# A change to a kernel

A Trainium2 kernel in raw Bass. Each change is traced through the code before it is run; then its result is given, and at the end why.

## The inputs

From the reference program:

~~~python
D_MODEL = 1024
BATCH = 1
SEQ = 256
DEPTH = 1
D_MIX = 512
N_BRANCH = 3
GLA_HEADS = 4
GLA_DK = 64
GLA_DV = 128
GLA_RANK = 16
GLA_TAU = 16.0
GLA_CHUNK = 64
POOL_WINDOWS = (2, 4, 8, 16)
POOL_GROUPS = 4
POOL_GC = D_MIX // POOL_GROUPS
MOBA_HEADS = 8
MOBA_DH = D_MIX // MOBA_HEADS
MOBA_BLOCK = 256
MOBA_TOPK = 3
MOBA_QBLOCK = 128
D_FF = -(-8 * D_MODEL // (3 * 256)) * 256
EPS = 1e-6
NEG = -1e30
IN_SIZES = (GLA_HEADS * GLA_DK, GLA_HEADS * GLA_DK, GLA_HEADS * GLA_DV, GLA_RANK,
            GLA_HEADS * GLA_DV, D_MIX, D_MIX, D_MIX, D_MIX, N_BRANCH * D_MODEL)
D_IN = sum(IN_SIZES)
D_FF_2 = 2816
HEAD_DIM = 64
NSA_HEADS = 8
NSA_KV_GROUPS = 2
NSA_HPG = NSA_HEADS // NSA_KV_GROUPS
CMP_BLOCK = 32
CMP_STRIDE = 16
CMP_HIDDEN = 256
SEL_BLOCK = 64
SEL_TOP_N = 16
SEL_Q_BLOCK = 64
WINDOW = 512
WIN_Q_BLOCK = 128
FOX_HEADS = 8
FOX_Q_BLOCK = 128
MEM_LEN = 256
MEM_HEADS = 4
MEM_HEAD_DIM = D_MODEL // MEM_HEADS
NUM_BUCKETS = 32
MAX_DISTANCE = 128
RMS_EPS = 1e-6
def setup_inputs(seed=0):
    out = dict(first_inputs(seed))
    for name, value in second_inputs(seed + 1).items():
        if name != "x":
            out[name + "_2"] = value
    return out
def setup_inputs(seed=0):
    import zlib
    import numpy as np
    out = dict(_drawn_inputs(seed))
    spreads = {}
    factors = {'gla_b_g': 2.933,
     'ffn1_norm_2': 8.0,
     'mix_norm_2': 8.0,
     'cmp_pos_k_2': 8.0,
     'cmp_pos_v_2': 3.42,
     'mem_q_norm_2': 8.0,
     'mem_kv_norm_2': 8.0,
     'ffn2_norm_2': 23.991,
     'final_norm_2': 8.378}
    for name, (base, spread) in spreads.items():
        noise = np.random.default_rng([zlib.crc32(name.encode()), seed]).standard_normal(out[name].shape)
        drawn = base * np.exp(spread * noise) if base else spread * noise
        out[name] = __import__('jax').numpy.asarray(drawn.astype(out[name].dtype))
    for name, factor in factors.items():
        out[name] = (out[name] * factor).astype(out[name].dtype)
    return out
~~~

## The kernel

This version passes the check below. Parts that the changes do not touch are left out, as marked.

~~~python
import itertools
from contextlib import ExitStack
import numpy as np
import concourse.bass as bass
from concourse import mybir
F32 = mybir.dt.float32
F32R = mybir.dt.float32r
U8 = mybir.dt.uint8
ALU = mybir.AluOpType
ACT = mybir.ActivationFunctionType
AX = mybir.AxisListType.X
NEG = -1e30
EPS = 1e-6
T = 256
D = 1024
FF = 2816
UNIT = 1024
NRAW = 4
# ... lines 19 to 21 left out
AHEAD = 2
# ... lines 23 to 72 left out
def unit_plan():
    units, chunks, at, held = [], {}, 0, []
    for name, weight, cols, rows in weight_chunks():
        n = len(cols) * (2 if isinstance(weight, tuple) else 1)
        kt = min(rows // 128, max(1, UNIT // n))
# ... lines 78 to 90 left out
C_ID, C_CM, C_INV, C_ROW, C_RST = 0, 128, 512, 576, 577
C_ALL = 577 + 256
def constants():
# ... lines 94 to 107 left out
    parts = []
# ... lines 109 to 113 left out
    alibi = np.concatenate(parts, 1)
    hot = np.zeros((33, 512), f)
# ... lines 116 to 126 left out
N_COLS = sum(w for _, w in COLS.values())
# ... lines 128 to 130 left out
        self.sem, self.n, self.value = sem, 0, {}
    def did(self, *key):
        self.n += 1
        if Signal.counting:
            self.value[key] = self.n
        assert self.value[key] == self.n, (self.sem.name, key)
        return self.sem, 1
    def at(self, *key):
        return self.sem, self.value.get(key, 0) if Signal.counting else self.value[key]
class Landing:
    def __init__(self, sem, times=1):
        self.sem, self.times = sem, times
    def at(self):
        return self.sem, 16 * self.times
# ... lines 145 to 147 left out
    def wait_ge(self, sem, value):
        if self.seen.get(sem.name, 0) < value:
            self.seen[sem.name] = value
            self.e.wait_ge(sem, value)
# ... lines 152 to 157 left out
class Banks:
# ... lines 159 to 163 left out
    def take(self, ring, *key):
        first, n = (0, 4) if ring == "big" else (4, 4)
# ... lines 166 to 170 left out
    def tile(self, *key):
        return self.tiles[self.where.get(key, (4, 1))[0]]
    def first(self, *key):
# ... lines 174 to 182 left out
    def out(self, *key):
        b, n = self.where.get(key, (4, 0))
        return self.sem_out[b], n
    def emptied(self, *key):
        return self.sem_out[self.where.get(key, (4, 0))[0]], 1
class Split:
    def __init__(self, hi, lo, first, ready, second=None, both=None):
        self.hi, self.lo, self.first, self.ready, self.second, self.both = hi, lo, first, ready, second, both
    def of(self, f, n):
        hi, lo, first = self.second if self.second and f >= 4 else (self.hi, self.lo, self.first)
        return hi[:, first + f:first + f + n, :], lo[:, first + f:first + f + n, :]
    def h(self, k):
        return self.of(k, 1)[0][:, 0, :]
    def l(self, k):
# ... lines 197 to 203 stand in the diff
            **{f"cq{h}": ("b", "n5") for h in range(4)}}
for _n in range(6):
    PRODUCTS[f"gt{_n}"] = ("a", "n0")
for _n in range(4):
    PRODUCTS[f"gg{_n}"] = ("a", "n3")
for _n in range(2):
    for _name, _of in (("br0", "gla"), ("br1", "pool"), ("br2", "yc"), ("wo", "mixed"), ("up1", "ofox"), ("up0", "onsa"),
                       ("mo", "y"), ("co", "co"), ("f0dn", "f0"), ("f1dn", "f1"), ("f2dn", "f2")):
        PRODUCTS[f"{_name}{_n}"] = ("a", _of)
for _n in range(NCH):
    for _name, _of in (("f0", "n1"), ("f1", "n2"), ("f2", "n6")):
# ... lines 215 to 221 stand in the diff
    STEPS[f"first{_i}"], STEPS[f"second{_i}"] = 2, 3 if _i == 5 else 4
for _i in range(3):
    for _n in range(NCH):
        STEPS[f"turn{_i}_{_n}"] = 5
THEN = {"fox": ("sel", 0), "sel": ("win", 2)}
def order(chunks, n_units):
# ... lines 228 to 232 left out
    def tick():
        for name in list(left):
            yield "step", name, 0, 0
            left[name] -= 1
            n, ahead = THEN.get(name, (None, 0))
# ... lines 238 to 247 left out
    def do(name):
        yield "do", name, 0, 0
    def product(name, mid={}, end_first=False, ahead=0, open_end=False, lead=AHEAD):
        for j, u in enumerate(chunks[name]):
            yield from split_to(u + lead)
            if j in mid:
                yield from mid[j]()
            yield "unit", name, j, u
            if end_first and u == chunks[name][-1]:
                yield "end", name, 0, 0
            yield from tick()
            if u == chunks[name][-1]:
                yield from split_to(u + ahead)
        if not end_first and not open_end:
            yield "end", name, 0, 0
    def at_once(name):
        def mid():
            spawn(name)
            yield from tick()
        return mid
    def ffn(i, first=0):
# ... lines 269 to 275 stand in the diff
            yield from split_to(u + AHEAD)
# ... lines 277 to 287 stand in the diff
    yield from do("first_unit")
    split[0] = 1
    yield from do("load_x0")
# ... lines 291 to 293 left out
    mid = {1: "quarter0_2", 3: "squares0_0", 4: "squares0_1"}
# ... lines 295 to 312 left out
        yield from product(name, ahead=AHEAD + 1 if name in ("gr", "mv") else 0, lead=AHEAD + 1 if name == "pu" else AHEAD)
# ... lines 314 to 364 left out
    yield from drain("fox")
# ... lines 366 to 369 left out
    yield from product("up00")
    spawn("y_first")
# ... lines 372 to 382 stand in the diff
    yield from do("row3")
    yield from woven(("f2gu0", "f2gu1"), {1: at_once("second6")}, {"f2gu0": "turn2_0", "f2gu1": "turn2_1"})
    yield from ffn(2, 2)
    yield from product("f2dn0", {10: drain})
# ... lines 387 to 390 left out
def build(nc, io):
    with ExitStack() as ctx:
        def sem(name):
            return ctx.enter_context(nc.semaphore(name))
# ... lines 395 to 408 left out
        hT = fix.new("hT", [128, 2, 8, T], F32R)
        hT_hi, hT_lo = hT[:, 0], hT[:, 1]
        raw = [fix.new(f"raw{i}", [128, UNIT]) for i in range(NRAW)]
        fix.off += (hT.manual_sbuf_range[0] - fix.off) % 512
        whi, wlo = ({}, {}), ({}, {})
# ... lines 414 to 418 left out
        cst = fix.new("cst", [128, C_ALL])
        cols = fix.new("cols", [128, N_COLS])
        row = fix.new("row", [128, D])
# ... lines 422 to 431 left out
        ident = cst[:, C_ID:C_ID + 128]
# ... lines 433 to 438 left out
        gv, gr = m1.new("gv", [128, 2, 512]), m1.new("gr", [128, 2, 512])
        mq, mk = m1.new("mq", [128, 4, T]), m1.new("mk", [128, 4, T])
        mv = m1.new("mv", [128, 2, 512])
        pu = m1.new("pu", [128, 4, 16 + T])
        gqk_off = m1.off
        gqk = m1.new("gqk", [128, 4, T])
# ... lines 445 to 449 left out
        msk = m1.new("msk", [128, 8, 128], U8)
        wg2 = m1.new("wg2", [128, 256], off=acc_off + 5120)
        wpl = m1.new("wpl", [128, 4, 128])
        g1T = m1.new("g1T", [128, 256], off=acc_off + 4096)
        gnw = m1.new("gnw", [128, 128])
# ... lines 455 to 458 left out
        memT = m1.new("memT", [128, 8, T], off=r2 + 16384)
# ... lines 460 to 468 left out
        alibi = m1.new("alibi", [128, 8 * 384], off=r2 + 16384)
# ... lines 470 to 526 left out
        hot = m2.new("hot", [128, 512], off=onsa.manual_sbuf_range[0])
# ... lines 528 to 572 left out
        psum = ctx.enter_context(nc.psum_tensor("ps", [128, 8, 512], F32))
        banks = [psum[:, i, :] for i in range(8)]
        ps = Banks(banks, [sem(f"bank{i}_full") for i in range(8)], [sem(f"bank{i}_out") for i in range(8)])
        s_raw = [sem(f"weights_landed{i}") for i in range(NRAW)]
        s_out = sem("output_stored")
        signals = []
        def signal(name):
            signals.append(Signal(sem(name)))
            return signals[-1]
        w_hi, w_lo, used = signal("weights_upper"), signal("weights_lower"), signal("unit_multiplied")
        x_hi, x_lo, x_new = signal("features_upper"), signal("features_lower"), signal("x_updated")
        squared, sums, root_v, root = signal("squares"), signal("sums_of_squares"), signal("root_var"), signal("root")
        polish, diag_v, wide_r = signal("root_polish"), signal("root_diagonal"), signal("root_across")
        ones_set, expo_set, warm = signal("ones_set"), signal("exponent_set"), signal("first_table")
        gated = signal("gates_mixed")
# ... lines 588 to 593 stand in the diff
        peak, expd, recip = signal("row_peaks"), signal("row_exponentials"), signal("row_reciprocals")
        normed = signal("rows_normalised")
        fox_g = signal("fox_biases")
        fox_a, fox_v, nsa_v, nsa_a = (signal(n) for n in ("fox_activations", "fox_decay", "nsa_small", "nsa_gelu"))
        tbl_v, kv_v, mem_v, mem_a = (signal(n) for n in ("table_row", "kv_scaled", "mem_small", "mem_exponentials"))
# ... lines 599 to 608 stand in the diff
        units, chunks, _ = unit_plan()
        plan = list(order(chunks, len(units)))
        ends = {name: chunks[name][-1] for name in chunks}
        loaded = {u: PRODUCTS[name][0] != "a" for name in chunks for u in chunks[name]}
        def slot(ws, u):
            return ws[loaded[u]][u % NSPL]
        class Norm:
# ... lines 616 to 619 left out
            def wide(self, p=128, n=2):
                return split_tokens(self.rT[0:p, :].unsqueeze(1).to_broadcast([p, n, T]))
        def on_bank(tag):
            return lambda k: ps.out("x", tag, k // 2)
# ... lines 624 to 630 stand in the diff
        parts["pool"] = Split(br_hi, br_lo, 4, on_bank("pool"))
        parts["yc"] = Split(yc_hi, yc_lo, 0, lambda k: ps.out("moba", "values", 1))
        parts["mixed"] = Split(hT_hi, hT_lo, 4, on_bank("mixed"), (br_hi, br_lo, 0))
# ... lines 634 to 639 left out
        norms = [Norm(i, f"n{i}", memx if i == 4 else x) for i in range(7)]
# ... lines 641 to 647 left out
            return {0: 2, 4: 4, 5: 2}.get(i, 3)
        def before_root(i):
            return {4: 2}.get(i, 0)
# ... lines 651 to 656 stand in the diff
                yield from ()
            return task
        def later(work, n=1):
            def task():
                for _ in range(n):
                    yield
                work()
            return task
        def score_pairs(name, qb):
            lower, upper = ((0, 2, 4, 6), (1, 3, 5, 7)) if name in ("moba", "fox") else ((0, 1, 2, 3), (4, 5, 6, 7))
# ... lines 667 to 705 left out
        def tensor(q):
# ... lines 707 to 710 left out
            def unit(name, j, u):
                kind, of = PRODUCTS[name]
                xs, ids = parts[of], chunks[name]
# ... lines 714 to 725 stand in the diff
                if u == 0:
                    for k in range(kt):
                        q.wait_ge(*x_hi.at("n0", "feature", k))
                        q.wait_ge(*w_hi.at(u, k))
# ... lines 730 to 732 left out
                        q.wait_ge(*xs.ready(k))
# ... lines 734 to 736 left out
                        q.wait_ge(*w_lo.at(u, k))
# ... lines 738 to 740 left out
                    r.then_inc(*used.did(u))
                    return
                if u == 1:
                    q.wait_ge(*xs.ready(kt - 1))
                    for k in range(kt):
                        q.wait_ge(*w_hi.at(u, k))
# ... lines 747 to 799 left out
                elif kind == "d":
                    for f in range(n // 128):
                        o, c = out[f], slice(128 * f, 128 * f + 128)
                        for k in range(kt):
                            e.matmul(o[:, :], hi[:, k, c], xs.hl(k0 + k), start=first and k == 0, stop=False,
# ... lines 805 to 810 stand in the diff
                        e.matmul(o, hi[:, k, :], in_turn(xs.h(k)), start=k == 0, stop=False)
                        e.matmul(o, lo[:, k, :], in_turn(xs.h(k)), start=False, stop=False)
                        r = e.matmul(o, hi[:, k, :], in_turn(xs.l(k)), start=False, stop=k == kt - 1)
                if name != "f2dn1" or j < len(ids) - 2:
                    r.then_inc(*used.did(u))
            def last_units(j, last, u, kt, n, k0, out, xs):
# ... lines 817 to 828 left out
                if j == last:
# ... lines 830 to 832 left out
                    rest = ps.take("big", "last_columns")
                    q.wait_ge(*ps.empty("last_columns"))
                    of(u - 1, k0 - kt, 1, 256, n, rest[:, 0:256], True).then_inc(*used.did(u - 1))
# ... lines 836 to 852 left out
            def across(i):
# ... lines 854 to 856 left out
                q.wait_ge(*ps.empty("across", i))
                for t in range(2):
                    r = e.matmul(s[:, 128 * t:128 * t + 128], ones[:, :], diag[:, t, :], start=True, stop=True)
                r.then_inc(*ps.filled("across", i))
            def rest(i):
                for _ in range(gaps(i)):
                    yield
                if i != 5:
                    across(i)
            def gla():
# ... lines 867 to 875 stand in the diff
                    yield
                for pr in range(2):
# ... lines 878 to 948 left out
            def together(name, score, value, ready, values_ready):
# ... lines 950 to 958 left out
                def values(qb):
# ... lines 960 to 964 left out
                    for f in range(4):
                        for k in range(qb + 1):
                            for half_ in range(2):
                                h = 2 * f + half_
                                r = e.matmul(s[64 * half_:64 * half_ + 64, 128 * f:128 * f + 128], value(h, k),
                                             PTs[qb][:, h * (qb + 1) + k, :], start=f == 0 and k == 0, stop=k == qb,
# ... lines 971 to 979 stand in the diff
                if name == "moba":
                    yield
# ... lines 982 to 1005 left out
            def fox():
# ... lines 1007 to 1124 left out
            def gf_tokens():
# ... lines 1126 to 1165 left out
            def first(i):
# ... lines 1167 to 1176 left out
            def y_half(n):
                turned("y", 4 * n, 4, lambda t: y2[:, t, 512 * n:512 * n + 512], lambda t: gated.at("y", 0, n, t))
            def new(i, n):
                half(i, n)
            run(q, unit=unit,
                do={"begin": begin,
                    **{f"new{i}_{n}": lambda i=i, n=n: new(i, n) for i in (1, 2) for n in range(2)}},
                tasks={"gla": gla, "pool": pool, "moba": moba, "fox": fox, "cmp": cmp, "sel": lambda: selected(0, "sel"),
                       "win": lambda: selected(1, "win"), "rel": rel_bias,
# ... lines 1186 to 1192 stand in the diff
        def scalar(q):
            e = q.e
            def split(u):
                if u >= NSPL:
# ... lines 1197 to 1203 stand in the diff
                    if tag in given:
                        p2 = given[tag][0][:, f:f + 2, :]
                        q.wait_ge(*given[tag][1][f // 2].at())
                    else:
                        p2 = ps.tile("x", tag, f // 2)[:, :].rearrange("p (i t) -> p i t", i=2)
                        q.wait_ge(*ps.full("x", tag, f // 2))
                        if tag == "co":
                            p2, hi = in_order(ps.tile("x", tag, f // 2)[:, :]), split_tokens(hi)
                    if scale is None:
                        e.activation(hi, p2, ACT.Copy).then_inc(*x_hi.did(tag, f // 2))
                    else:
                        if tag != "n0":
                            q.wait_ge(*land["cols"].at())
                        e.activation(hi[:, 0, :], p2[:, 0, :], ACT.Identity, scale=weight_of(tag, scale, f))
                        e.activation(hi[:, 1, :], p2[:, 1, :], ACT.Identity,
                                     scale=weight_of(tag, scale, f + 1)).then_inc(*x_hi.did(tag, f // 2))
            def first_unit():
                hi, _ = parts["n0"].of(0, 2)
                q.wait_ge(*land["xT0"].at())
                for k in range(2):
                    e.activation(hi[:, k, :], xT[:, k, :], ACT.Identity, scale=xT_at[:, k:k + 1]).then_inc(*x_hi.did("n0", "feature", k))
# ... lines 1225 to 1227 left out
                    else:
                        q.wait_ge(*land["raw0"].at())
                    e.activation(slot(whi, 0)[:, w], raw[0][:, w], ACT.Copy).then_inc(*w_hi.did(0, c))
            def half(i, n):
                upper(norms[i].dst, 4 * n, 4, norms[i].name)
            def square(out, in_, accum, *key, scale=1.0):
                if squared.n:
                    q.wait_ge(squared.sem, squared.n)
# ... lines 1236 to 1240 left out
            def rows_out(name, out):
                m = norm_of(name)
                for t in range(2):
                    o = out[:, t, :]
                    q.wait_ge(*used.at(ends[name]))
# ... lines 1246 to 1251 stand in the diff
                    q.wait_ge(*used.at(ends[name]))
                    q.wait_ge(*root.at(m.i))
                    e.activation(out[:, t, :], ps.tile(name, t)[:, :], ACT.Sigmoid,
                                 scale=m.r[:, t:t + 1]).then_inc(*ps.emptied(name, t))
# ... lines 1256 to 1258 left out
            def out_gr():
                for t in range(2):
                    q.wait_ge(*used.at(ends["gr"]))
                    q.wait_ge(*root.at(0))
                    e.activation(gr[:, t, :], ps.tile("gr", t)[:, :], ACT.Silu,
                                 scale=norms[0].r[:, t:t + 1]).then_inc(*ps.emptied("gr", t))
            def out_rms(i, name, n):
                ss = small("all", 4, "rms", i, "ss")
                for t in range(2):
                    q.wait_ge(*used.at(ends[name]))
# ... lines 1269 to 1423 left out
            def gf_tokens():
                yield
                q.wait_ge(*ps.full("gf_tokens"))
                e.activation(gf[:, :, :], ps.tile("gf_tokens")[:, 0:64].rearrange("p (t c) -> p t c", t=2),
                             ACT.Sigmoid).then_inc(*ps.emptied("gf_tokens"))
            def back(i):
# ... lines 1430 to 1437 left out
                s, mx, total = ps.tile("mem", "scores", h), small("m2", 2, "mem", "peak", h), small("m2", 2, "mem", "sums", h)
# ... lines 1439 to 1447 left out
                e.activation(PT_hi[:, h, :, :], ps.tile("mem", "turned", h)[:, :].rearrange("p (i t) -> p i t", i=4),
                             ACT.Copy).then_inc(*mem_a.did("upper", h))
                yield
                upper("co", 2 * h, 2)
            def first(i):
# ... lines 1453 to 1484 left out
            def standard_deviation(t):
                q.wait_ge(*squared.at("end", 1, 2 * t))
                q.wait_ge(*end_v.at("mean", t))
                e.activation(small("end", 1, "deviation", t), es[:, 2 + 2 * t:3 + 2 * t], ACT.Sqrt, scale=1.0 / D,
                             bias=small("end", 1, "mean", t)).then_inc(*end_a.did("deviation", t))
            def end_first():
# ... lines 1491 to 1495 left out
            def end():
# ... lines 1497 to 1501 left out
                for t in range(2):
                    q.wait_ge(*end_v.at("root", t))
                    q.wait_ge(*end_v.at("first", t))
                    q.wait_ge(*used.at(chunks["f2dn1"][-3]))
                    e.activation(xe[:, t, 0:512], xrow[:, t, :], ACT.Identity,
# ... lines 1507 to 1513 stand in the diff
            for n in range(4):
                ended[f"gg{n}"] = lambda n=n: sigmoids(f"gg{n}", gg[:, :, 512 * n:512 * n + 512])
# ... lines 1516 to 1525 left out
            run(q, split=split, end=ended,
                do={"begin": begin, "first_unit": first_unit,
                    **{f"quarter0_{n}": lambda n=n: upper("n0", 2 * n, 2, norms[0].name) for n in range(1, 4)},
                    **{f"squares0_{n}": lambda n=n: squares0(n) for n in range(2)}, **{f"back{i}": lambda i=i: back(i) for i in range(4)},
                    **{f"new{i}_{n}": lambda i=i, n=n: new(i, n) for i in (1, 2) for n in range(2)},
                    "end": end},
# ... lines 1532 to 1538 stand in the diff
            e = q.e
# ... lines 1540 to 1547 stand in the diff
                          else ps.tile("x", tag, f // 2)[:, :].rearrange("p (i t) -> p i t", i=2))
                    hi, lo = parts[tag].of(f, 2)
                    if tag == "co":
                        p2, hi, lo = in_order(ps.tile("x", tag, f // 2)[:, :]), split_tokens(hi), split_tokens(lo)
                    q.wait_ge(*x_hi.at(tag, f // 2))
                    if scale is None:
                        r = e.tensor_tensor(lo, p2, hi.bitcast(F32), ALU.subtract)
                    else:
                        for i in range(2):
                            r = e.scalar_tensor_tensor(
                                out=lo[:, i, :], in0=p2[:, i, :], scalar=weight_of(tag, scale, f + i),
                                in1=hi[:, i, :].bitcast(F32), op0=ALU.mult, op1=ALU.subtract)
                    r.then_inc(*(x_lo.did(tag, f // 2) if tag in given else ps.emptied("x", tag, f // 2)))
            def first_unit():
                hi, lo = parts["n0"].of(0, 2)
                for k in range(2):
                    q.wait_ge(*x_hi.at("n0", "feature", k))
                    e.scalar_tensor_tensor(out=lo[:, k, :], in0=xT[:, k, :], scalar=xT_at[:, k:k + 1], in1=hi[:, k, :].bitcast(F32),
                                           op0=ALU.mult, op1=ALU.subtract).then_inc(*(x_lo.did("n0", 0) if k else x_lo.did("n0", "first")))
                    c, w = pieces(0)[k]
                    q.wait_ge(*w_hi.at(0, c))
                    e.tensor_tensor(slot(wlo, 0)[:, w], raw[0][:, w], slot(whi, 0)[:, w].bitcast(F32),
                                    ALU.subtract).then_inc(*w_lo.did(0, c))
# ... lines 1571 to 1595 left out
            def across(i):
                q.wait_ge(*ps.full("across", i))
                e.tensor_copy(norms[i].rT[:, :], ps.tile("across", i)[:, 0:T]).then_inc(*ps.emptied("across", i))
            def rest(i):
                root_sum(i)
                for _ in range(before_root(i)):
                    yield
                rstd(norms[i].r, 2, "all", i)
                if i == 5:
                    q.wait_ge(*root.at(5))
                    e.tensor_scalar(small("m2", 2, "mem", "scale"), norms[5].r, 1.0 / 16, None, ALU.mult).then_inc(*mem_v.did("scale"))
                    return
                diagonal(i)
                for _ in range(gaps(i) - before_root(i)):
                    yield
                across(i)
            def kept(name, out, scale=1.0, n=2):
                m = norm_of(name)
                for i in range(n):
                    p2, o = in_order(ps.tile(name, i)[:, :]), split_tokens(out[:, 2 * i:2 * i + 2, :])
                    q.wait_ge(*used.at(ends[name]))
                    q.wait_ge(*ps.out("across", m.i))
                    if scale == 1.0 or name == "qk" and i == 0:
                        r = e.tensor_tensor(o, p2, m.wide(), ALU.mult)
                    else:
                        for f in range(2):
# ... lines 1622 to 1627 stand in the diff
                q.wait_ge(*ps.out("across", m.i))
                e.tensor_tensor(split_tokens(out[0:n, :].unsqueeze(1)), in_order(ps.tile(name, 0)[0:n, 0:T]), m.wide(n, 1),
                                ALU.mult).then_inc(*ps.emptied(name, 0))
            def out_gr():
                for t in range(2):
                    g4 = gr[:, t, :].rearrange("p (h d) -> p h d", h=4)
                    q.wait_ge(*ps.out("gr", t))
                    q.wait_ge(*land["gnw"].at())
                    e.tensor_tensor(g4, g4, gnw[:, :].unsqueeze(1).to_broadcast([128, 4, 128]),
                                    ALU.mult).then_inc(*gr_v.did(t))
                e.memset(pu[:, :, 0:16], 0.0).then_inc(*pu_z.did())
            def out_pu():
                for i in range(2):
                    p2 = in_order(ps.tile("pu", i)[:, :])
                    q.wait_ge(*used.at(ends["pu"]))
                    q.wait_ge(*ps.out("across", 0))
                    e.tensor_tensor(split_tokens(pu[:, 2 * i:2 * i + 2, 16:272]), p2, norms[0].wide(),
                                    ALU.mult).then_inc(*ps.emptied("pu", i))
            def out_mixed(name, i, n, key, gate, out, tmp, last):
                for t in range(2):
                    gsl = gate[:, t, 1024 * i + 512 * n:1024 * i + 512 * n + 512]
                    o = out[:, t, 512 * n:512 * n + 512]
                    q.wait_ge(*used.at(ends[name]))
# ... lines 1651 to 2049 left out
            def back(i):
                hi, lo, whole, _ = backs[i]
                q.wait_ge(*mem_a.at("back", i))
                e.tensor_tensor(lo, whole, hi.bitcast(F32), ALU.subtract).then_inc(*mem_v.did("back", i))
# ... lines 2054 to 2060 left out
                e.tensor_reduce(mx, ps.tile("mem", "scores", h)[:, :].rearrange("p (i t) -> p i t", i=2), AX,
                                ALU.max).then_inc(*mem_v.did("max", h))
# ... lines 2063 to 2070 left out
                e.tensor_tensor(cP[:, :, h, :], cP[:, :, h, :], spread(rec, 256), ALU.mult).then_inc(*normed.did("mem", h))
                yield
                q.wait_ge(*mem_a.at("upper", h))
                e.tensor_tensor(PT_lo[:, h, :, :], ps.tile("mem", "turned", h)[:, :].rearrange("p (i t) -> p i t", i=4),
                                PT_hi[:, h, :, :].bitcast(F32), ALU.subtract).then_inc(*ps.emptied("mem", "turned", h))
                yield
                lower("co", 2 * h, 2)
            def first(i):
# ... lines 2079 to 2084 left out
            def end_first():
# ... lines 2086 to 2089 left out
                    e.tensor_tensor(xrow[:, t, :], x[:, t, 0:512], row[:, 0:512], ALU.mult).then_inc(*end_v.did("first", t))
            def end():
# ... lines 2092 to 2156 left out
                q.wait_ge(*end_v.at("root", 1))
                for i in (1, 2):
                    q.wait_ge(*end_v.at("added", i))
# ... lines 2160 to 2166 stand in the diff
            for n in range(2):
                for i in range(3):
                    ended[f"br{i}{n}"] = lambda i=i, n=n: out_mixed(
# ... lines 2170 to 2185 left out
            run(q, split=split, end=ended,
                do={"begin": begin, "first_unit": first_unit,
                    **{f"quarter0_{n}": lambda n=n: lower("n0", 2 * n, 2, norms[0].name) for n in range(1, 4)},
                    "sum0": lambda: sum_of(0), "sum1": lambda: sum_of(1), **{f"back{i}": lambda i=i: back(i) for i in range(4)},
                    **{f"new{i}_{n}": lambda i=i, n=n: half(i, n) for i in (1, 2) for n in range(2)},
# ... lines 2191 to 2197 stand in the diff
        def gpsimd(q):
            e = q.e
            def power(y, total, n, mean, stage, *key):
# ... lines 2201 to 2205 left out
            def rest(i):
                q.wait_ge(*sums.at(i))
                power(norms[i].r, norms[i].s2, 2, 1.0 / D, "all", i)
                for _ in range(gaps(i)):
                    yield
# ... lines 2211 to 2272 left out
        def sync(q):
            e = q.e
            def load(name, out, in_):
                e.dma_start(out, in_).then_inc(land[name].sem, 16)
# ... lines 2277 to 2294 left out
            def row2():
# ... lines 2296 to 2383 left out
            def end():
# ... lines 2385 to 2392 left out
            for i in range(4):
# ... lines 2394 to 2400 left out
                for c, sem in enumerate((land["raw0"].sem, s_raw[0])):
                    src = bass.AP(tensor=io["wflat"].tensor, offset=off + n * c, ap=[[2 * n, 128], [1, n]])
                    e.dma_start(raw[0][:, n * c:n * c + n], src).then_inc(sem, 16)
# ... lines 2404 to 2406 left out
                split(0)
            def load_x(t):
# ... lines 2409 to 2415 stand in the diff
                tasks={"memory": memory, "moba": moba, "rel": rel_bias, "decay": decay, "cmp": across_halves, "w1": load_w1})
        Signal.counting = True
# ... lines 2418 to 2440 left out
def lay_out(inputs):
    arrays = {n: np.ascontiguousarray(inputs[n]) for n in _RAW}
    units, chunks, total = unit_plan()
    flat = np.empty(total, np.float32)
    for name, weight, cols, rows in weight_chunks():
# ... lines 2446 to 2454 left out
    cols = np.zeros((128, N_COLS), np.float32)
# ... lines 2456 to 2468 left out
def kernel(**inputs):
# ... lines 2470 to 2473 left out
    io = {n[3:]: nc.dram_tensor(n, a.shape, mybir.dt.from_np(a.dtype), kind="ExternalInput").ap()
          for n, a in arrays.items()}
    io["out"] = nc.dram_tensor("out", (1, T, D), F32, kind="ExternalOutput").ap()
# ... lines 2477 to 2479 left out
~~~

## The check

Each version is built for the chip and then run in the instruction-level simulator with its race detector on. The run must end, and the outputs must be finite and agree with the reference within bounds. A version can fail by a data race, a semaphore race, a deadlock, NaN or inf, wrong values, a read of memory that it has not written, or a refusal by the build. The simulator fills memory that was never written with NaN and refuses most reads of bytes that still belong to an earlier tile.

## Change 1, to the kernel above

~~~diff
--- before.py
+++ after.py
@@ -197,7 +197,7 @@
         return self.of(k, 1)[1][:, 0, :]
     def hl(self, k):
         return self.both[:, :, k, :].rearrange("p s (a b) -> p s b a", a=2)
-PRODUCTS = {"qk": ("b", "n0"), "g1": ("s", "n0"), "gv": ("a", "n0"), "gr": ("a", "n0"), "pu": ("b", "n0"),
+PRODUCTS = {"qk": ("b", "n0"), "g1": ("k", "n0"), "gv": ("a", "n0"), "gr": ("a", "n0"), "pu": ("b", "n0"),
             "mq": ("b", "n0"), "mk": ("b", "n0"), "mv": ("a", "n0"), "qf": ("b", "n3"), "kf": ("b", "n3"),
             "vf": ("a", "n3"), "gf": ("s", "n3"), "kv": ("b", "n3"), "qn": ("b", "n3"), "ksw": ("b", "n3"),
             "vsw": ("a", "n3"), "mkv0": ("b", "n4"), "mkv1": ("b", "n4"), "mkv2": ("a", "n4"), "mkv3": ("a", "n4"),
@@ -215,7 +215,7 @@
         PRODUCTS[f"{_name}gu{_n}"] = ("d", _of)
 NORMS = ("norm_mix_pre", "norm_ffn_pre", "ffn1_norm_2", "mix_norm_2", "mem_kv_norm_2", "mem_q_norm_2", "ffn2_norm_2")
 STEPS = {"gla": 26, "pool": 5, "moba": 14, "fox": 10, "decay": 5, "cmp": 11, "sel": 10, "win": 10, "mixed_first": 3, "mixed_second": 2, "rel": 17, "memory": 20, "w1": 15,
-         "gf_tokens": 2, "y_first": 1, "y_second": 1, **{f"mem{h}": 4 for h in range(4)}, "end_first": 2}
+         "gf_tokens": 2, "y_first": 1, "y_second": 2, **{f"mem{h}": 4 for h in range(4)}, "end_first": 2}
 for _i in range(7):
     STEPS[f"rest{_i}"] = 4
 for _i in (3, 5, 6):
@@ -269,7 +269,7 @@
         for c in range(first, NCH):
             yield from product(f"f{i}gu{c}")
             spawn(f"turn{i}_{c}")
-    def woven(halves, mid={}, then={}, ahead=0):
+    def woven(halves, mid={}, then={}, ahead=0, end_first=()):
         n = len(chunks[halves[0]]) // 2
         for i, (name, j) in enumerate((name, j) for first in (0, n) for name in halves for j in range(first, first + n)):
             u = chunks[name][j]
@@ -277,11 +277,14 @@
             if i in mid:
                 yield from mid[i]()
             yield "unit", name, j, u
+            if j == 2 * n - 1 and name in end_first:
+                yield "end", name, 0, 0
             yield from tick()
             if u == chunks[halves[1]][-1]:
                 yield from split_to(u + ahead)
+            if j == 2 * n - 1 and name not in end_first:
+                yield "end", name, 0, 0
             if j == 2 * n - 1:
-                yield "end", name, 0, 0
                 if name in then:
                     spawn(then[name])
     yield from do("begin")
@@ -372,11 +375,11 @@
     yield from product("up01")
     yield from drain()
     spawn("y_second")
-    yield from woven(("mo0", "mo1"), {i + 2: lambda i=i: do(f"back{i}") for i in range(4)}, then={"mo0": "first5"})
+    yield from woven(("mo0", "mo1"), {i + 4: lambda i=i: do(f"back{i}") for i in range(2)}, then={"mo0": "first5"})
     yield from drain()
-    yield from woven(("cq0", "cq1"), {1: at_once("second5")}, {"cq0": "mem0", "cq1": "mem1"})
+    yield from woven(("cq0", "cq1"), {1: at_once("second5")}, {"cq0": "mem0", "cq1": "mem1"}, end_first=("cq1",))
     for h in (2, 3):
-        yield from product(f"cq{h}", end_first=True)
+        yield from product(f"cq{h}", {} if h == 3 else {i: lambda i=i: do(f"back{i + 2}") for i in range(2)}, end_first=h == 3)
         spawn(f"mem{h}")
     yield from woven(("co0", "co1"), then={"co0": "first6"})
     yield from drain()
@@ -588,6 +591,7 @@
         silu, hid_v, hid_h, hid_l = (signal(n) for n in ("ffn_silu", "ffn_product", "ffn_upper", "ffn_lower"))
         hid_s, hid_g, half_root = signal("ffn_second_parts"), signal("ffn_gate_scaled"), signal("root_halved")
         rms_v = signal("rms_product")
+        g1_s, g1_v = signal("g1_second_half"), signal("g1_scaled")
         gla_a, gla_v = signal("gla_activations"), signal("gla_elementwise")
         pool_g, pool_v = signal("pool_windows"), signal("pool_difference")
         gr_a, gr_v, pu_z = signal("gate_silu"), signal("gate_scaled"), signal("pool_margin")
@@ -599,10 +603,11 @@
         end_v, end_a = signal("end_products"), signal("end_scaled")
         part_done = signal("last_product_parts")
         land = {n: Landing(sem("l_" + n)) for n in (
-            "raw0", "xT0", "xT1", "xT2", "xT3", "memT", "x0", "x1", "ident", "cst", "cols", "msk", "wg2", "wpl", "gnw", "row", "alibi", "row2", "pos0", "pos1", "hot",
+            "raw0", "xT0", "xT1", "xT2", "xT3", "memT", "x0", "x1", "ident", "cst", "cols", "msk", "wpl", "gnw", "row", "alibi", "row2", "pos0", "pos1", "hot",
             "tbl", "w2k0", "w2k1", "w2v", "mem", "decays", "dec0", "dec1", "scr", "row3", "ck_out",
             "cv_out", "ck", "cv")}
         land["kvx"] = Landing(sem("l_kvx"), 2)
+        land["wg2"] = Landing(sem("l_wg2"), 2)
         land["wide"] = Landing(sem("l_wide"), 4)
         land.update({f"rel{i}": Landing(sem(f"l_rel{i}"), 2) for i in range(2)})
         land.update({f"w1{i}": Landing(sem(f"l_w1{i}"), 4) for i in range(2)})
@@ -624,7 +629,7 @@
         def on_lower(tag):
             return lambda k: x_lo.at(tag, k // 2)
         parts = {f"n{i}": Split(hT_hi, hT_lo, 0, on_bank(f"n{i}"), both=hT) for i in range(7)}
-        parts["n0"] = Split(hT_hi, hT_lo, 0, lambda k: x_lo.at("n0", k // 2) if k else x_lo.at("n0", "first"))
+        parts["n0"] = Split(hT_hi, hT_lo, 0, lambda k: x_lo.at("n0", k // 2) if k else x_lo.at("n0", "first"), both=hT)
         parts["n4"] = Split(n4_hi, n4_lo, 0, on_lower("n4"))
         given = {"n0": (xT, [land[f"xT{i}"] for i in range(4)]), "n4": (memT, [land["memT"]] * 4)}
         parts["gla"] = Split(br_hi, br_lo, 0, on_bank("gla"))
@@ -651,6 +656,15 @@
         def pieces(u):
             _, k, n, _ = units[u]
             return [(c, slice(n * c, n * c + n)) for c in range(k)] if u < NFIRST else [(0, slice(0, k * n))]
+        def both_parts(u):
+            _, k, n, _ = units[u]
+            return slot(whi, u)[:, 0:2 * k * n].rearrange("p (k n) -> p k n", n=2 * n)
+        def part_of(u, i):
+            n = units[u][2]
+            return both_parts(u)[:, :, n * i:n * i + n]
+        def raw_of(u):
+            _, k, n, _ = units[u]
+            return raw[u % NRAW][:, 0:k * n].rearrange("p (k n) -> p k n", n=n)
         def once(work):
             def task():
                 work()
@@ -714,12 +728,12 @@
                 _, kt, n, k0 = units[u]
                 hi = slot(whi, u)[:, 0:kt * n].rearrange("p (k n) -> p k n", n=n)
                 lo = slot(wlo, u)[:, 0:kt * n].rearrange("p (k n) -> p k n", n=n)
-                n_out = {"a": 2, "b": n // 256, "d": n // 128, "s": 1}[kind]
+                n_out = {"a": 2, "b": n // 256, "d": n // 128, "s": 1, "k": 1}[kind]
                 if j == 0:
                     for i in range(n_out):
                         ps.take("big", name, i)
                         q.wait_ge(*ps.empty(name, i))
-                    if kind == "s":
+                    if kind in "sk":
                         ps.turn["big"] += 1
                 out = [ps.tile(name, i) for i in range(n_out)]
                 first, last = j == 0, j == len(ids) - 1
@@ -805,6 +819,9 @@
                                      skip_group_check=True)
                             r = e.matmul(o[:, 0:256], lo[:, k, c], in_turn(xs.h(k0 + k)), start=False,
                                          stop=last and k == kt - 1, skip_group_check=True)
+                elif kind == "k":
+                    for k in range(kt):
+                        r = e.matmul(out[0][0:2 * n, :], both_parts(u)[:, k, :], xs.hl(k), start=k == 0, stop=k == kt - 1)
                 else:
                     o = out[0][0:n, 0:T]
                     for k in range(kt):
@@ -867,9 +884,9 @@
                 s = ps.take("small", "gla_logits")
                 q.wait_ge(*ps.empty("gla_logits"))
                 q.wait_ge(*land["wg2"].at())
-                q.wait_ge(*ps.out("g1", 0))
+                q.wait_ge(*g1_v.at())
                 for f in range(2):
-                    r = e.matmul(s[:, 256 * f:256 * f + 256], wg2[0:16, 128 * f:128 * f + 128], g1T[0:16, :],
+                    r = e.matmul(s[:, 256 * f:256 * f + 256], wg2[0:32, 128 * f:128 * f + 128], g1T[0:32, :],
                                  start=True, stop=True)
                 r.then_inc(*ps.filled("gla_logits"))
                 for _ in range(6):
@@ -971,9 +988,12 @@
                                              skip_group_check=True, tile_position=(0, 64 * half_))
                     r.then_inc(*ps.filled(name, "values", qb))
                 scores(0, 0)
-                yield
+                if name != "fox":
+                    yield
                 scores(1, 0)
                 yield
+                if name == "fox":
+                    yield
                 scores(1, 1)
                 yield
                 yield
@@ -1186,7 +1206,7 @@
                        "memory": memory, "gf_tokens": gf_tokens, **{f"mem{h}": lambda h=h: mem_head(h) for h in range(4)},
                        "mixed_first": later(lambda: mixed_half(0), 2),
                        "mixed_second": later(lambda: mixed_half(1)),
-                       "y_first": once(lambda: y_half(0)), "y_second": once(lambda: y_half(1)),
+                       "y_first": once(lambda: y_half(0)), "y_second": later(lambda: y_half(1)),
                        "rest0": lambda: rest(0), "rest1": lambda: rest(1), "rest2": lambda: rest(2),
                        "first3": once(lambda: first(3)), "first5": once(lambda: first(5)), "first6": once(lambda: first(6)),
                        "second3": lambda: second(3), "second5": lambda: second(5), "second6": lambda: second(6)})
@@ -1197,7 +1217,10 @@
                     q.wait_ge(*used.at(u - NSPL))
                 for c, w in pieces(u):
                     q.wait_ge(s_raw[u % NRAW], 16 * (u // NRAW + 1))
-                    e.activation(slot(whi, u)[:, w], raw[u % NRAW][:, w], ACT.Copy).then_inc(*w_hi.did(u, c))
+                    if u == ends["g1"]:
+                        e.activation(part_of(u, 0), raw_of(u), ACT.Copy).then_inc(*w_hi.did(u, c))
+                    else:
+                        e.activation(slot(whi, u)[:, w], raw[u % NRAW][:, w], ACT.Copy).then_inc(*w_hi.did(u, c))
             def upper(tag, f0, n, scale=None):
                 for f in range(f0, f0 + n, 2):
                     hi, _ = parts[tag].of(f, 2)
@@ -1246,6 +1269,10 @@
                     q.wait_ge(*root.at(m.i))
                     e.activation(o, ps.tile(name, t)[:, 0:o.shape[-1]], ACT.Identity,
                                  scale=m.r[:, t:t + 1]).then_inc(*ps.emptied(name, t))
+            def out_g1():
+                q.wait_ge(*used.at(ends["g1"]))
+                e.activation(g1T[0:32, :].rearrange("p (a j) -> p a j", a=2),
+                             ps.tile("g1", 0)[0:32, 256:512].rearrange("p (j a) -> p a j", a=2), ACT.Copy).then_inc(*g1_s.did())
             def sigmoids(name, out):
                 m = norm_of(name)
                 for t in range(2):
@@ -1507,7 +1534,7 @@
                                  scale=small("end", 1, "r", t)).then_inc(*end_a.did(t))
                 q.wait_ge(*end_a.at(1))
                 e.dma_start(io["out"].rearrange("a (k p) d -> p (a k) d", p=128)[:, 1, 0:512], xe[:, 1, 0:512]).then_inc(s_out, 16)
-            ended = {"gv": lambda: rows_out("gv", gv), "gr": out_gr, "mv": lambda: rows_out("mv", mv),
+            ended = {"gv": lambda: rows_out("gv", gv), "g1": out_g1, "gr": out_gr, "mv": lambda: rows_out("mv", mv),
                      "vf": lambda: rows_out("vf", vf), "vsw": out_vsw}
             for n in range(6):
                 ended[f"gt{n}"] = lambda n=n: sigmoids(f"gt{n}", gates[:, :, 512 * n:512 * n + 512])
@@ -1532,7 +1559,7 @@
                 tasks={"gla": gla, "pool": pool, "moba": moba, "fox": lambda: together("fox"), "decay": once(decay), "cmp": cmp, "sel": lambda: together("sel"), "win": lambda: together("win"), "memory": memory,
                        "gf_tokens": gf_tokens, **{f"mem{h}": lambda h=h: mem_head(h) for h in range(4)},
                        "mixed_first": later(lambda: upper("mixed", 0, 4), 2), "mixed_second": later(lambda: upper("mixed", 4, 4)),
-                       "y_first": once(lambda: upper("y", 0, 4)), "y_second": once(lambda: upper("y", 4, 4)), "end_first": end_first,
+                       "y_first": once(lambda: upper("y", 0, 4)), "y_second": later(lambda: upper("y", 4, 4)), "end_first": end_first,
                        "first3": lambda: first(3), "first5": lambda: first(5), "first6": lambda: first(6),
                        "second3": lambda: second(3), "second5": lambda: second(5), "second6": lambda: second(6), **turns})
         def vector(q):
@@ -1540,8 +1567,11 @@
             def split(u):
                 for c, w in pieces(u):
                     q.wait_ge(*w_hi.at(u, c))
-                    e.tensor_tensor(slot(wlo, u)[:, w], raw[u % NRAW][:, w], slot(whi, u)[:, w].bitcast(F32),
-                                    ALU.subtract).then_inc(*w_lo.did(u, c))
+                    if u == ends["g1"]:
+                        e.tensor_tensor(part_of(u, 1), raw_of(u), part_of(u, 0).bitcast(F32), ALU.subtract).then_inc(*w_lo.did(u, c))
+                    else:
+                        e.tensor_tensor(slot(wlo, u)[:, w], raw[u % NRAW][:, w], slot(whi, u)[:, w].bitcast(F32),
+                                        ALU.subtract).then_inc(*w_lo.did(u, c))
             def lower(tag, f0, n, scale=None):
                 for f in range(f0, f0 + n, 2):
                     p2 = (given[tag][0][:, f:f + 2, :] if tag in given
@@ -1622,6 +1652,14 @@
                             r = e.scalar_tensor_tensor(out=o[:, f], in0=p2[:, f], scalar=scale, in1=m.wide()[:, f],
                                                        op0=ALU.mult, op1=ALU.mult)
                     r.then_inc(*ps.emptied(name, i))
+            def sum_g1():
+                g = g1T[0:32, :].rearrange("p (a j) -> p a j", a=2)
+                q.wait_ge(*used.at(ends["g1"]))
+                q.wait_ge(*g1_s.at())
+                e.tensor_tensor(g, ps.tile("g1", 0)[0:32, 0:256].rearrange("p (j a) -> p a j", a=2), g, ALU.add).then_inc(*ps.emptied("g1", 0))
+                q.wait_ge(*ps.out("g1", 0))
+                q.wait_ge(*ps.out("across", 0))
+                e.tensor_tensor(g1T[0:32, :], g1T[0:32, :], norms[0].rT[0:32, :], ALU.mult).then_inc(*g1_v.did())
             def few(name, n, out):
                 m = norm_of(name)
                 q.wait_ge(*used.at(ends[name]))
@@ -2160,7 +2198,7 @@
                 q.wait_ge(*used.at(chunks["f2dn1"][-3]))
                 e.scalar_tensor_tensor(out=xe[:, 1, 512:1024], in0=x[:, 1, 512:1024], scalar=of_token("r", 1), in1=row[:, 512:1024],
                                        op0=ALU.mult, op1=ALU.mult).then_inc(*end_v.did("second", 1))
-            ended = {"qk": lambda: kept("qk", gqk, 0.125), "g1": lambda: few("g1", 16, g1T), "gr": out_gr, "pu": out_pu,
+            ended = {"qk": lambda: kept("qk", gqk, 0.125), "g1": sum_g1, "gr": out_gr, "pu": out_pu,
                      "mq": lambda: kept("mq", mq, 0.125), "mk": lambda: kept("mk", mk), "qf": lambda: kept("qf", qf, 0.125),
                      "kf": lambda: kept("kf", kf), "gf": lambda: few("gf", 32, gfT), "kv": out_kv,
                      "qn": lambda: kept("qn", qn, 0.125), "ksw": out_ksw}
@@ -2191,7 +2229,7 @@
                     "end": end},
                 tasks={"gla": gla, "pool": pool, "moba": moba, "fox": fox, "decay": once(decay), "cmp": cmp, "sel": lambda: selected(0, "sel"), "win": lambda: selected(1, "win"), "rel": rel_bias, "memory": memory,
                        **{f"mem{h}": lambda h=h: mem_head(h) for h in range(4)}, "mixed_first": later(lambda: lower("mixed", 0, 4), 2), "mixed_second": later(lambda: lower("mixed", 4, 4)),
-                       "y_first": once(lambda: lower("y", 0, 4)), "y_second": once(lambda: lower("y", 4, 4)), "end_first": end_first, "rest0": lambda: rest(0), "rest1": lambda: rest(1),
+                       "y_first": once(lambda: lower("y", 0, 4)), "y_second": later(lambda: lower("y", 4, 4)), "end_first": end_first, "rest0": lambda: rest(0), "rest1": lambda: rest(1),
                        "rest2": lambda: rest(2), "first3": once(lambda: first(3)), "first5": once(lambda: first(5)),
                        "first6": once(lambda: first(6)), "second3": lambda: second(3), "second5": lambda: second(5),
                        "second6": lambda: second(6), **turns})
@@ -2409,7 +2447,8 @@
                 load(f"x{t}", x[:, t, :], xin[:, t, :])
             def load_x1():
                 load_x(1)
-                load("wg2", wg2[0:16, :], io["gla_w_g2"].rearrange("a r c -> (a r) c"))
+                for i in range(2):
+                    load("wg2", wg2[16 * i:16 * i + 16, :], io["gla_w_g2"].rearrange("a r c -> (a r) c"))
                 load("ident", cst[:, 0:128], io["c_cst"][:, 0:128])
             run(q, split=split, do={"first_unit": first_unit, "load_x0": lambda: load_x(0), "load_x1": load_x1, "late_constants": late_constants, "row2": row2, "mixer2": mixer2, "row3": row3, "put_by": put_by, "recall": recall,
                             "end": end},
~~~

### Trace

1. The diff, in order.
 - `PRODUCTS["g1"]` goes from kind "s" to "k".
 - `STEPS["y_second"]` goes from 1 to 2.
 - `woven` gains `end_first`.
 - In the plan, `back0/1` move to trips 4 and 5 of `mo`; `back2/3` move into `cq2`; `cq1` ends before its tick and `cq2` after.
 - New signals `g1_s` and `g1_v`. `land["wg2"]` becomes two DMAs (32).
 - `parts["n0"]` gains `both=hT`.
 - Helpers `both_parts`, `part_of`, `raw_of` address the `whi` slot and `raw`.
 - `unit` gets a "k" branch: one big bank, 32 rows by 512 columns.
 - `gla` waits `g1_v` and contracts 32 rows of `wg2` and `g1T`.
 - `together` on the tensor queue issues fox `scores(1, 0)` one step earlier.
 - `y_second` becomes `later` on three queues.
 - Scalar and vector `split` special-case g1; `out_g1` and `sum_g1` replace `few("g1", ...)`; sync loads `wg2` twice.

2. Shapes of g1. GLA_RANK is 16, so n = 16 and `kt = min(1024 // 128, max(1, 1024 // 16))` = 8: one unit, and `ends["g1"]` names it. `both_parts` covers `[:, 0:256]` as 8 by 32, inside a 1024-element slot. `part_of(u, 0)` is columns 0-15 of each k, `part_of(u, 1)` columns 16-31. `raw_of` is 8 by 16 over 128 elements. The activation and the subtract therefore have equal shapes.

3. Who writes the 256 columns? Scalar writes the upper parts, then `w_hi.did(u, c)`. Vector waits `w_hi.at(u, c)`, writes the lower parts into the same slot, then `w_lo.did(u, c)`. Could vector overwrite the previous tenant of the slot? Scalar first waits `used.at(u - NSPL)`, and vector's wait on `w_hi` follows that. The next tenant's scalar write waits `used(u)`. If `pieces(u)` gave several pieces, the whole write would repeat; that needs u < NFIRST, and NFIRST's value is left out. `unit` has staged forms for u == 0 and u == 1; g1's unit number is not printed either.

4. Does the tensor queue wait for the lower parts before the first "k" matmul? The general waits are left out. The complete `else` branch reads `lo[:, k, :]` and `xs.l(k)` with no wait inside, and g1 used that branch before. Its waits for `w_lo` and both feature parts must therefore precede the branches, and "k" inherits them.

5. The operands. `both_parts(u)[:, k, :]` is [128, 32]. `xs.hl(k)` is `both[:, :, k, :]` as [128, 2, 128, 2], 512 moving columns; n0 now has `both`. The output `out[0][0:32, :]` is exactly one 2 KiB bank. The Trainium skill's PSUM page allows 512 fp32 per matmul; k = 0 carries `start`, k = 7 `stop`, a single group. `kind in "sk"` keeps the extra ring turn and `n_out` is 1, so bank numbering is unchanged.

6. Token order. `hl` emits column 256s + 2b + a for token 128a + b. `out_g1` reads columns 256-511 as `(j a) -> a j` and writes `(a j)`, which restores natural order. `sum_g1` reads columns 0-255 by the same view. `rT` comes from `across`, with columns 128t onward, also natural. The orders agree.

7. The arithmetic. Rows 0-15 hold the upper weight times (upper + lower x), rows 16-31 the lower weight times the same. `wg2` rows 16-31 repeat rows 0-15, so the 32-row contraction adds both halves: the product plus a tiny lower-lower term. The scale by `rT[0:32, :]` is per token and uniform over rows. Values hold.

8. Order of `g1T` and its bank. Scalar waits `used`, writes `g1T`, increments `g1_s`. Vector waits `g1_s` before reading the bank, so the two engines never meet in that bank. Its add has one PSUM and one SBUF input; it increments the emptied semaphore, and `ps.out("g1", 0)` precedes the second, same-engine read of `g1T`. The VectorE page says a same-engine read-after-write needs a semaphore; that wait supplies it. The multiply's inputs both start at partition 0. `gla` waits `g1_v`. The release count stays one per bank use, because only the add calls `emptied`.

9. Could `out_g1` stall scalar into a cycle? It waits only for the g1 unit, whose splits and features come earlier in the common plan. `sum_g1` needs `across` 0, as `few` did, and `g1_s` from the same end event. No later scalar work is needed. It closes.

10. `wg2`: `load` adds 16 to `l_wg2` twice, and `Landing(..., 2).at()` is 32, the full count. The DMA page warns that intermediate counts say nothing; only the full count is waited for. Rows 0-31 are all written. The tile spans 128 partitions already, so no space is added. The semaphore for `wg2` is moved rather than doubled; two signals are new. The printed names are short of the 256 on the core, of which some are reserved.

11. `y_second`: `later` yields once, so two steps, matching STEPS, on tensor, scalar and vector alike. `mo` has n = 512, kt = 2, four units per half, n = 2 in `woven`. Trips 0-3 use features 0-3; features 4-7 begin at trip 4. The work runs in the tick of trip 1, before its use.

12. `back0` and `back1` run at trips 4 and 5 of eight, so they exist. `cq2` has 256 columns, kt 4, two units: j = 0 and 1 both fire. `mem0` is spawned after trip 2 of the `cq` weave, takes step 1 at trip 3, step 2 after `cq2` j = 0, step 3 after j = 1. Are values needed before `back2` or `back3`? The `backs` table and the values matmul are left out. The printed tail of `mem_head` puts PT, a yield, then `upper("co", ...)`, with four steps; a values product at step 4 follows both. Scores at step 1 can need only pieces 0 and 1 if those are the keys, which is plausible from mkv0 to mkv3 but not printed. This stays the least certain point, along with whether the sources of pieces 2 and 3 stay untouched for longer.

13. `cq1` ending before the tick: `mem1` is still spawned after it. `cq2`'s end after the tick still precedes the `mem2` spawn. Nothing in that tick is a head-2 task.

14. Fox: the yields before `scores(1, 1)` stay at two, so the step total is unchanged; only the issue of `scores(1, 0)` moves up. Two groups of 1024 columns take two banks each, four of the small ring's four, and fit. Bank waits still go through `ps.empty`, so an early issue waits rather than overwrites. A cycle would need another task's release sitting behind work that itself waits for `scores(1, 0)` or for what follows it on the tensor queue; the lines that could show it are left out.

15. Weighing. The g1 rewrite is consistent in shape, token order, ordering and counts. The riskiest new access is vector's write into `whi`, closed by `q.wait_ge(*w_hi.at(u, c))`, with the tensor read closed by the pre-branch wait. What remains open is the later `back2/3` and the fox bank pressure, both possible only through unseen lines; a deadlock or race there would be the alternative. The forecast is a pass.

Verdict before the run: it passes the check (chance of passing: 80 in 100).

### Result

The version passed the check. It also gave the right result on a Trainium2 chip.

## Why change 1 passed

A near version read memory that it had not written, or went out of bounds:

~~~text
RuntimeError: Attempt to read data for sbuf tensor cm_oT_hi_183 (id: 141) accessed memory that's potentially conflicting with
  - m2_Pb_142 (line 408, 
~~~

From that version to this one:

~~~diff
--- before.py
+++ after.py
@@ -285,4 +285,5 @@
             if j == 2 * n - 1 and name not in end_first:
                 yield "end", name, 0, 0
+            if j == 2 * n - 1:
                 if name in then:
                     spawn(then[name])
~~~

The change splits what used to be one block in `woven`. Before it, `if j == 2 * n - 1:` guarded both the `"end"` event and `spawn(then[name])`. Now `cq1` is in `end_first`, so its `"end"` comes before the tick and its second `"end"` is skipped by `name not in end_first`. The spawn must still happen, and the separate line `if j == 2 * n - 1:` does that: at `cq1`'s j = 1 (two units, n = 1) `mem1` is spawned.

The near version lacked that line, so the spawn sat under `name not in end_first` and `mem1` was never started on any queue. Head 1's `upper("co", 2 * h, 2)` and `lower("co", 2 * h, 2)`, features 2 and 3, were then never issued. The message says a read of `cm_oT_hi` hit bytes that potentially conflict with `m2_Pb`; the reader is likely the `co0`/`co1` product. `out` takes its bank and count from `self.where.get(key, (4, 0))`, so a key that was never taken gives a wait for 0, which would explain an unwritten read instead of a hang; the `co` ready function is not printed.

The rule, from the code and the message: each consumer's producing task must be spawned. The passing kernel before the change had one guard for both events.

The trace in hindsight. The forecast was right. Step 13 touched the deciding place, "`mem1` is still spawned after it", but quoted no line; the separate guard `if j == 2 * n - 1:` is what makes it true, and step 15 named the `whi` write as riskiest instead. Step 12's claim about what scores at step 1 need, and step 14's bank count and possible cycle for fox, rested on left-out lines; step 4 inferred waits from left-out lines. The pass settles those doubts for the simulated run. The chip run gave the right result, which does not prove every ordering.

To carry over. When a schedule helper gains a case that emits an event early, check that everything else under the old guard, here `spawn(then[name])`, still runs for that case, and which later read depends on it.
